# A change to a kernel

A Trainium2 kernel in raw Bass. Each change is traced through the code before it is run; then its result is given, and at the end why.

## The inputs

From the reference program:

~~~python
D_MODEL = 1024
BATCH = 1
SEQ = 256
DEPTH = 1
CHUNK = 64
NORM_EPS = 1e-5
SB_HEADS = 8
SB_HEAD_DIM = 64
SB_WIDTH = SB_HEADS * SB_HEAD_DIM
Q_BLOCK = 128
POOL_WINDOWS = (2, 4, 8, 16)
POOL_GROUPS = len(POOL_WINDOWS)
POOL_GROUP_DIM = 128
POOL_WIDTH = POOL_GROUPS * POOL_GROUP_DIM
MIX_WIDTH = SB_WIDTH + POOL_WIDTH
IN_PROJ_WIDTH = 3 * SB_WIDTH + POOL_WIDTH
N_EXPERTS = 32
TOP_K = 4
D_FF = D_MODEL
SWIGLU_LIMIT = 7.0
SWIGLU_ALPHA = 1.702
EXPERT_BLOCK = 256
kernel_name = "stickbreak_pool_hybrid_moe"
_drawn_inputs = setup_inputs
def setup_inputs(seed: int = 0) -> dict:
    key = jax.random.key(seed)
    ks = jax.random.split(key, 17)
    f32 = jnp.float32
    nrm = lambda k, shape, s: jax.random.normal(k, shape, f32) * s
    L = DEPTH
    return {
        "x": jax.random.normal(ks[0], (BATCH, SEQ, D_MODEL), f32),
        "norm1_g": 1.0 + nrm(ks[1], (L, D_MODEL), 0.02),
        "w_in": nrm(ks[2], (L, D_MODEL, IN_PROJ_WIDTH), D_MODEL ** -0.5),
        "sb_norm_g": 1.0 + nrm(ks[3], (L, SB_WIDTH), 0.02),
        "w_pool": nrm(ks[4], (L, POOL_GROUPS, POOL_GROUP_DIM, POOL_GROUP_DIM), POOL_GROUP_DIM ** -0.5),
        "pool_scale": 1.0 + nrm(ks[5], (L, POOL_GROUPS, POOL_GROUP_DIM), 0.02),
        "w_out": nrm(ks[6], (L, MIX_WIDTH, D_MODEL), MIX_WIDTH ** -0.5),
        "norm2_g": 1.0 + nrm(ks[7], (L, D_MODEL), 0.02),
        "w_router": nrm(ks[8], (L, D_MODEL, N_EXPERTS), D_MODEL ** -0.5),
        "b_router": nrm(ks[9], (L, N_EXPERTS), 0.01),
        "w_gate_up": nrm(ks[10], (L, N_EXPERTS, D_MODEL, 2 * D_FF), D_MODEL ** -0.5),
        "b_gate_up": nrm(ks[11], (L, N_EXPERTS, 2 * D_FF), 0.02),
        "w_down": nrm(ks[12], (L, N_EXPERTS, D_FF, D_MODEL), D_FF ** -0.5),
        "b_down": nrm(ks[13], (L, N_EXPERTS, D_MODEL), 0.02),
        "final_norm_g": 1.0 + nrm(ks[14], (D_MODEL,), 0.02),
    }
def setup_inputs(seed=0):
    import zlib
    import numpy as np
    out = dict(_drawn_inputs(seed))
    spreads = {}
    factors = {'b_router': 2.869, 'b_gate_up': 6.653, 'b_down': 7.547, 'final_norm_g': 2.869}
    for name, (base, spread) in spreads.items():
        noise = np.random.default_rng([zlib.crc32(name.encode()), seed]).standard_normal(out[name].shape)
        drawn = base * np.exp(spread * noise) if base else spread * noise
        out[name] = __import__('jax').numpy.asarray(drawn.astype(out[name].dtype))
    for name, factor in factors.items():
        out[name] = (out[name] * factor).astype(out[name].dtype)
    return out
~~~

## The kernel

This version passes the check below. Parts that the changes do not touch are left out, as marked.

~~~python
from contextlib import ExitStack
import concourse.bass as bass
from concourse import mybir
F32 = mybir.dt.float32
I32 = mybir.dt.int32
BF16 = mybir.dt.bfloat16
ALU = mybir.AluOpType
ACT = mybir.ActivationFunctionType
AX_X = mybir.AxisListType.X
P = 128
EPS = 1e-5
TOP_K = 4
# ... lines 13 to 18 left out
def build(nc, x, norm1_g, w_in, sb_norm_g, w_pool, pool_scale, w_out, norm2_g, w_router, b_router,
          w_gate_up, b_gate_up, w_down, b_down, final_norm_g, out):
    _, S, D = x.shape
    NIN = w_in.shape[2]
    _, NE, _, F2 = w_gate_up.shape
    F = F2 // 2
    SBW = sb_norm_g.shape[1]
    _, NG, GC, _ = w_pool.shape
    HD = 64
    TT = S // P
    KD = D // P
    KF = F // P
    NPAIR = SBW // P
    HALF = 512
    assert (S, D, F, NIN, NE, SBW, NG, GC) == (256, 1024, 1024, 2048, 32, 512, 4, 128)
    CHUNK = 2048
    RING = 16
    UP_CHUNKS = KD
    DOWN_CHUNKS = KF // 2
    PER_EXPERT = UP_CHUNKS + DOWN_CHUNKS
    BODY = 4
    PAIRS = 5
    FIRST = 2 + 2 * PAIRS
    NLOOP = (NE - FIRST) // BODY
    PER_PAIR, PER_BODY = 2 * PER_EXPERT, BODY * PER_EXPERT
    EXTRA = 6
    PLACES = RING + EXTRA
    FRONT, LATE = [12, 13, 14, 15, 0, 1], [RING + 4, RING + 5]
    BACK = [*range(2, 8), *range(RING, RING + 4), *range(8, 12)]
    ONCE, SIXTH, ONCE_PLACE = 7, 6, PLACES
    FIRST_PLACES = FRONT + [RING + 5, ONCE_PLACE] + BACK + LATE
    SHARED, LAST = 5, 11
    PAIR_PLACES = (FRONT + BACK + LATE)[0::2] + [(FRONT + BACK)[2 * SHARED]]
    ROUND_OF = (0, 1, 2, 3, 8, 9, 4, LAST)
    ROUND = [PAIR_PLACES[p] for p in ROUND_OF]
    QUAD = 4
    assert len(FIRST_PLACES) == PER_PAIR and sorted(ROUND) == list(range(0, RING, 2))
    assert PER_BODY % RING == 0 and UP_CHUNKS == 8 and DOWN_CHUNKS == 4 and (NE - FIRST) % BODY == 0
    def slot_of(n, stage="ring"):
        if stage == "first":
            return FIRST_PLACES[n]
        if stage in ("second", "pair"):
            return PAIR_PLACES[n // 2] + n % 2
        return ROUND[n // 2 % len(ROUND)] + n % 2
    SINGLE = range(20, 24)
    SINGLE_LOAD = 0
    FIRST_PAIR = [(r, c) for r in range(2) for c in range(UP_CHUNKS)]
    FIRST_PAIR += [(r, UP_CHUNKS + c) for r in range(2) for c in range(DOWN_CHUNKS)]
    def first_signals(pair, chunks=PER_PAIR):
        return sum(FIRST_PLACES[n] // 2 == pair for n in range(chunks)
                   if n not in (SIXTH, ONCE) and (n in SINGLE or n % 2 == 0))
    def pair_sem(p):
        return PAIR_PLACES[p & ~1 if p % 6 < UP_CHUNKS // 2 else p] // 2
    def pair_signal(p):
        return None if p % 6 < UP_CHUNKS // 2 and p % 2 else pair_sem(p)
    def pair_signals(pair, loads=LAST + 1):
        return sum(pair_signal(p) == pair for p in range(loads))
    def second_signals(pair, loads=LAST + 1):
        return (sum(PAIR_PLACES[p] // 2 == pair for p in range(loads))
                + (PAIR_PLACES[SINGLE_LOAD] // 2 == pair))
    def finer_signals(pair):
# ... lines 80 to 86 stand in the diff
        if stage == "pair":
            pair = pair_sem(n // 2)
            return (first_signals(pair) + second_signals(pair) + finer_signals(pair)
                    + pair_signals(pair, n // 2 + 1))
        if stage == "second":
            pair = PAIR_PLACES[n // 2] // 2
            return first_signals(pair) + second_signals(pair, n // 2 + 1)
# ... lines 94 to 108 stand in the diff
    LAST_LOADS += [(r, 8 + c, 36 + 4 * r + c) for r in range(2) for c in (0, 2)]
    LAST_SINGLE = 40
    rows = {
        "wgu": w_gate_up.rearrange("l e d f -> (l e d) f"),
        "wd": w_down.rearrange("l e f d -> (l e f) d"),
        "bgu": b_gate_up.rearrange("l e (r c) -> (l e) r c", c=HALF),
    }
    with ExitStack() as ctx:
        def sb(name, shape, dt=F32):
            return ctx.enter_context(nc.sbuf_tensor(name, shape, dt))
        def sem(name):
            return ctx.enter_context(nc.semaphore(name))
        ring = sb("ring", [P, RING * CHUNK])
# ... lines 122 to 125 left out
        WO_ROWS = (4, 6, 0, 2)
# ... lines 127 to 136 left out
        def part(lo, n, a=None):
# ... lines 138 to 150 left out
        gatec, upc = [part(1024 + HALF * i, HALF) for i in range(2)]
        hid1 = xT[:, 4:8, :]
        diag = [gatec[:, tt * P:(tt + 1) * P] for tt in range(TT)]
        wide = sb("wide", [P, D])
        ypair = wide[:]
        def ylast(r, half):
            c = HALF * (r ^ half)
            return wide[half * SLOTS:(half + 1) * SLOTS, c:c + HALF]
        hidT_all = wide[:].rearrange("p (a b) -> p a b", a=KF)
# ... lines 160 to 168 left out
        bias = sb("bias", [P, HALF])
        roots = bias[:, 0:S]
        spread = [bias[:, S + tt * P:S + (tt + 1) * P] for tt in range(TT)]
        row_of, sel = sb("row_of", [P, 2]), sb("sel", [P, P])
        vecs = sb("vecs", [16, P])
# ... lines 174 to 176 left out
        negtri, negones, before, headmean = [masks[:, P * i:P * (i + 1)] for i in range(4)]
# ... lines 178 to 185 left out
        gateT, bdown, fg = xT[:, 0:2, :], wrouter[:].rearrange("p k e -> p (k e)"), vecs[0:8, :]
# ... lines 187 to 197 left out
        bank = [acc[:, b // 2, (b % 2) * HALF:(b % 2 + 1) * HALF] for b in range(4)]
        bank += [ctx.enter_context(nc.psum_tensor(f"bank{i}", [P, HALF], F32)) for i in range(4, 8)]
        G1, SBG, PSC = vecT[:, 0:8], vecT[:, 8:12], vecT[:, 12:16]
        G2 = vecT[:, 16:24]
        def d_step(src, k):
            return src[:, k * P:(k + 1) * P]
        def by_steps(cols):
            return cols.rearrange("p (q s) -> p s q", s=QUAD)
        def step_cols(tt, lo, w):
            c, q = lo // HALF * HALF, lo % HALF // QUAD
# ... lines 208 to 214 stand in the diff
        wv_in, wu_in, wout_in = sem("wv_in"), sem("wu_in"), sem("wout_in")
# ... lines 216 to 222 stand in the diff
        out_done = sem("out_done")
        consts, ones_c, pool_c, iota_f, edge_c = map(sem, ("consts", "ones_c", "pool_c", "iota_f", "edge_c"))
        vec_t, vec_c, g1_c = sem("vec_t"), sem("vec_c"), sem("g1_c")
        warm = sem("warm")
        ssq, rtd, rinv, spread_ok, roots_ok, roots_c = map(
            sem, ("ssq", "rtd", "rinv", "spread_ok", "roots_ok", "roots_c"))
        tr, tr_c, tr_a, wrouter_c = map(sem, ("tr", "tr_c", "tr_a", "wrouter_c"))
        qk_ok, v_ok, u_ok, wo_half = map(sem, ("qk_ok", "v_ok", "u_ok", "wo_half"))
        q_c, k_c, v_c, v2_c, u_c = map(sem, ("q_c", "k_c", "v_c", "v2_c", "u_c"))
        win_add, win_out, mix_ok = map(sem, ("win_add", "win_out", "mix_ok"))
        z_ok, t1, t2, t3, l_add, l_ok, zc_ok, a_exp, a_ok, o_ok, o_c, sq_ok, ms_ok = map(
            sem, ("z_ok", "t1", "t2", "t3", "l_add", "l_ok", "zc_ok", "a_exp", "a_ok", "o_ok", "o_c",
                  "sq_ok", "ms_ok"))
        hs_rt, hs_inv, sbn = map(sem, ("hs_rt", "hs_inv", "sbn"))
        pool_ok, poolT_ok = sem("pool_ok"), sem("poolT_ok")
        wo_ok, x2_ok = sem("wo_ok"), sem("x2_ok")
        lp_ok, lp_c, g0_ok, x0_ok = map(sem, ("lp_ok", "lp_c", "g0_ok", "x0_ok"))
        lg_ok, lg_c, mx, ntop, t8, mr, mask_ok, ex_ok, exm_ok, den, gate_ok = map(
            sem, ("lg_ok", "lg_c", "mx", "ntop", "t8", "mr", "mask_ok", "ex_ok", "exm_ok", "den",
                  "gate_ok"))
        maskb_ok, rank_ok, rank_c, cnt_m, flag_ok, gtab_ok, gT_ok, gT_c, bd_ok = map(
            sem, ("maskb_ok", "rank_ok", "rank_c", "cnt_m", "flag_ok", "gtab_ok", "gT_ok", "gT_c",
                  "bd_ok"))
        pick_ok, info_ok, info_c, scat_ok, ga_ok, gb_ok, xa_ok, xb_ok = map(
            sem, ("pick_ok", "info_ok", "info_c", "scat_ok", "ga_ok", "gb_ok", "xa_ok", "xb_ok"))
        gc_ok, uc_ok, sig_ok, t_ok, h_ok, hT_ok, hT_c, y_lo, y_hi, comb_ok = map(
            sem, ("gc_ok", "uc_ok", "sig_ok", "t_ok", "h_ok", "hT_ok", "hT_c",
                  "y_lo", "y_hi", "comb_ok"))
        n_up, n_y, n_acc = map(sem, ("n_up", "n_y", "n_acc"))
        pre_ok, gain_c, y30, y31, *last_in = map(
            sem, ("pre_ok", "gain_c", "y30", "y31", "last_in0", "last_in1"))
        sum_ok, fsq, frt, finv, fmul, fin, fin_a = map(
            sem, ("sum_ok", "fsq", "frt", "finv", "fmul", "fin", "fin_a"))
        def once_half(gu):
            return wide[:] if gu == 0 else part(1024, 1024)
        def pair_place(slot):
            if slot >= RING + 4:
                return late[:]
            if slot >= RING:
                return part((slot - RING + 1) * CHUNK, 2 * CHUNK)
            return ring[:, slot * CHUNK:(slot + 2) * CHUNK]
        def quad_place(slot):
            if slot >= RING:
                return part(CHUNK, QUAD * CHUNK)
# ... lines 267 to 277 stand in the diff
        OUT_PARTS = [(0, 0, 0, HALF), (0, 1, HALF, HALF), (1, 2, 0, HALF), (1, 3, HALF, 2 * P),
                     (1, 7, HALF + 2 * P, 2 * P)]
        def head_rms(j):
            return xn[:, 0, S * j:S * (j + 1)]
        def rows_of(e, c, n):
            if c < UP_CHUNKS:
# ... lines 284 to 291 stand in the diff
            for tt in range(TT):
                sp.dma_start(xn[:, tt, :], x[0, tt * P:(tt + 1) * P, :]).then_inc(x_in[tt], 16)
            for k in range(KD):
                sp.dma_start(w_qk[:, k, :], w_in[0, k * P:(k + 1) * P, 0:2 * SBW]).then_inc(
                    wqk_in[k], 16)
            for w, col, done in ((w_v, 2 * SBW, wv_in), (w_u, 3 * SBW, wu_in)):
                for c in range(2):
                    sp.dma_start(w[:, 4 * c:4 * c + 4, :],
                                 w_in[0, c * HALF:(c + 1) * HALF, col:col + SBW].rearrange(
                                     "(k p) n -> p k n", p=P)).then_inc(done, 16)
            for c in range(4):
                row = WO_ROWS[c] * P
                sp.dma_start(w_o[:, 2 * c:2 * c + 2, :],
                             w_out[0, row:row + 2 * P, :].rearrange("(s p) n -> p s n", s=2)
                             ).then_inc(wout_in, 16)
            def load_two(e, c, s, done=None):
                src = rows_of(e, c, 2)
                dst = pair_place(s).rearrange("p (s f) -> p s f", s=src.shape[1])
                sp.dma_start(dst, src).then_inc(chunk_in[s // 2 if done is None else done], 16)
            def load_one(e, c, s, done=None):
                src = rows_of(e, c, 1)
                dst = place(s).rearrange("p (s f) -> p s f", s=src.shape[1])
                sp.dma_start(dst, src).then_inc(chunk_in[s // 2] if done is None else done, 16)
            def load_once(gu):
                sp.dma_start(once_half(gu).unsqueeze(1),
                             rows_of(*FIRST_PAIR[ONCE], 1)[:, :, gu * F:(gu + 1) * F]).then_inc(once_in, 16)
            def free_first(n):
                s = slot_of(n, "first")
# ... lines 320 to 325 left out
                elif s == RING:
# ... lines 327 to 329 left out
                elif s == RING + 2:
# ... lines 331 to 335 left out
                elif s == RING + 4:
                    sp.wait_ge(ssq, 10)
            def chunk(n):
                return FIRST_PAIR[n]
            def load_pair(e, p, done=None):
                load_two(e + p // 6, p % 6 * 2, PAIR_PLACES[p], done)
            def first_loads():
                load_one(*chunk(SIXTH), RING + 5, six_in)
# ... lines 344 to 349 stand in the diff
                    load_one(*chunk(n), slot_of(n, "first"))
                sp.wait_ge(lg_ok, 2)
                load_once(1)
                for h in range(2):
                    sp.wait_ge(chunks_used, h + 1)
                    load_one(2, h, PAIR_PLACES[0] + h)
                for p in range(1, LAST):
                    sp.wait_ge(chunks_used, 1 + max(n for n in range(PER_PAIR)
                                                    if FIRST_PLACES[n] // 2 == PAIR_PLACES[p] // 2))
                    load_pair(2, p)
                    if p == 2:
                        sp.wait_ge(chunks_used, SIXTH + 1)
                        load_one(*chunk(23), RING + 5)
            def pair_loads(e, finer=False):
                for p in range(LAST + 1):
                    up = p % 6 < UP_CHUNKS // 2
                    if up and p % 2 == 0 and not finer:
                        continue
                    sp.wait_ge(chunks_used, e * PER_EXPERT + (2 * p + 2))
                    if p == SHARED:
                        load_pair(e, LAST)
                    elif p == LAST:
                        load_pair(e + 2, SHARED)
                    elif up and not finer:
                        load_four(e + 2 + p // 6, p % 6 * 2 - 2, PAIR_PLACES[p - 1])
# ... lines 375 to 382 stand in the diff
                    sp.wait_ge(chunks_used, e * PER_EXPERT + 2 * j + 2)
                    load_two(FIRST, 2 * j, ROUND[j], ROUND[j & ~1] // 2)
                sp.wait_ge(chunks_used, e * PER_EXPERT + 10)
                load_two(FIRST + 1, 0, ROUND[6])
                sp.wait_ge(chunks_used, e * PER_EXPERT + 2 * SHARED + 2)
# ... lines 388 to 407 stand in the diff
                pair_loads(i * 2 + 4)
            ring_loads()
            for r in range(1, BODY):
                load_expert(FIRST + r, r * PER_EXPERT, max(0, RING - PER_EXPERT) if r == 1 else 0)
            with sp.Fori(0, NLOOP - 2) as i:
                for r in range(BODY):
                    load_expert(i * BODY + (FIRST + BODY + r), r * PER_EXPERT)
            base = NE - BODY
            for r in range(2):
                load_expert(base + r, r * PER_EXPERT, 0, r * PER_EXPERT >= LAST_FINE)
            base *= PER_EXPERT
            for r, c, m in LAST_LOADS:
                if m is None:
                    load_two(base // PER_EXPERT + 2 + r, c, RING + c - QUAD)
                elif m < LAST_SINGLE:
                    sp.wait_ge(chunks_used, base + m + 2 - RING)
                    load_two(base // PER_EXPERT + 2 + r, c, slot_of(m))
                else:
                    for n in range(2):
                        sp.wait_ge(chunks_used, base + m + n + 1 - RING)
                        src = rows_of(NE - 1, c + n, 1)
                        dst = place(slot_of(m) + n).rearrange("p (s f) -> p s f", s=src.shape[1])
                        sp.dma_start(dst, src).then_inc(
                            last_in[(m - LAST_SINGLE) // 2] if n else chunk_in[slot_of(m) // 2], 16)
# ... lines 432 to 434 left out
            sp.dma_start(out[0, P:2 * P, HALF:D], xn[:, 1, HALF:D]).then_inc(out_done, 16)
            sp.wait_ge(out_done, 48)
        @block.gpsimd
        def _(pool):
# ... lines 439 to 462 left out
            for gr in range(NG):
                pool.wait_ge(u_c, gr // 2 + 1)
                src = uT[:, gr, :]
                for lev in range(gr + 1):
                    w = 1 << lev
                    if n >= 1:
                        pool.wait_ge(win_add, n)
                    if lev == 0 and gr >= 1:
                        pool.wait_ge(mix_ok, gr)
                    dst = win[lev % 2]
                    g.tensor_tensor(dst[:, 16:16 + S], src[:, 16:16 + S], src[:, 16 - w:16 - w + S],
# ... lines 474 to 486 stand in the diff
            for tt in range(TT):
                act.wait_ge(tr, 2 * tt + 2)
                for k in range(4):
                    a.activation(hT[:, 4 + k, tt * P:(tt + 1) * P],
                                 bank[5 + 2 * tt][:, k * P:(k + 1) * P], ACT.Copy,
                                 scale=G1[:, 4 + k:5 + k]).then_inc(tr_a, 1)
            for tt in range(TT):
# ... lines 494 to 496 left out
                a.activation(stat[:, 2 + tt:3 + tt], stat[:, tt:tt + 1], ACT.Sqrt, scale=1.0 / D,
                             bias=epsc[:]).then_inc(rtd, 1)
            act.dma_start(wpool[:], w_pool[0].rearrange("g c d -> c g d")).then_inc(wpool_in, 16)
            act.dma_start(wrouter[:].rearrange("p (c s) e -> p c s e", s=4), w_router[0].rearrange(
                "(c p s) e -> p c s e", p=P, s=4)).then_inc(
# ... lines 502 to 508 stand in the diff
                for hf in range(2):
                    cols = slice(hf * HALF, (hf + 1) * HALF)
                    a.activation(step_cols(tt, hf * HALF, HALF), by_steps(xn[:, tt, cols]), ACT.Copy).then_inc(ssq, 1)
            def softplus_exp(j):
                t = lw[j % 2]
# ... lines 514 to 520 left out
            def softplus_log(j):
                t = lw[j % 2]
                act.wait_ge(t2, j + 1)
                a.activation(t[:], t[:], ACT.Ln, bias=1.0).then_inc(t3, 1)
# ... lines 525 to 542 left out
            def head_root(j):
                act.wait_ge(ms_ok, j + 1)
                lo = 0 if j >= 2 else S
                a.activation(head_rms(j), bank[4 + j % 2][:, lo:lo + S], ACT.Sqrt,
                             bias=epsc[:]).then_inc(hs_rt, 1)
# ... lines 548 to 563 left out
            head_root(1)
            pooled_out(0)
            weights_exp(2)
            weights_exp(3)
            square_out(2)
            pooled_out(1)
# ... lines 570 to 578 stand in the diff
            a.activation(stat[:, 6:7], stat[:, 4:5], ACT.Sqrt, scale=1.0 / D, bias=epsc[:]).then_inc(rtd, 1)
            act.wait_ge(x2_ok, 3)
            a.activation(xn[:, 1, 0:HALF], xres[:, 1, 0:HALF], ACT.Square,
                         accum_out=stat[:, 5:6]).then_inc(ssq, 1)
            act.wait_ge(ssq, 8)
            a.activation(stat[:, 9:10], stat[:, 5:6], ACT.Copy, scale=1.0 / D, bias=EPS).then_inc(ssq, 1)
# ... lines 585 to 588 left out
            a.activation(xn[:, 1, HALF:D], xres[:, 1, HALF:D], ACT.Square,
                         accum_out=stat[:, 8:9]).then_inc(ssq, 1)
            act.wait_ge(ssq, 10)
            a.activation(stat[:, 7:8], stat[:, 8:9], ACT.Sqrt, scale=1.0 / D,
                         bias=stat[:, 9:10]).then_inc(rtd, 1)
            for tt in range(TT):
                act.wait_ge(ntop, tt + 1)
                a.activation(ex[:, tt, :], lg[:, tt, 0:NE], ACT.Exp,
                             bias=negtop[:, tt:tt + 1]).then_inc(ex_ok, 1)
# ... lines 598 to 603 left out
            def last_gains():
                for c in range(2):
                    act.wait_ge(gain_ok, c + 1)
                    a.activation(fgrow[:, c * HALF:(c + 1) * HALF], (BY, BU)[c][:], ACT.Copy).then_inc(
# ... lines 608 to 611 left out
            def fast_hidden(e, dst=hidT):
                act.wait_ge(hT_ok, e + 1)
                a.activation(dst, BG[:].rearrange("p (j t) -> p j t", j=4), ACT.Copy).then_inc(hT_c, 1)
            def rows_out(used, r):
                act.wait_ge(chunks_used, used)
                lo = (r % 2) * SLOTS
                a.activation(ypair[lo:lo + SLOTS, 0:HALF], BY[0:SLOTS, :], ACT.Copy).then_inc(y_lo, 1)
            def fast_expert(e, r, gains=False):
# ... lines 620 to 623 left out
                rows_out((e + 1) * PER_EXPERT, r)
            with act.If(crowded):
# ... lines 626 to 636 left out
                def swap(n):
                    act.dma_start(place(RING + 4).rearrange("p (s f) -> p s f", s=1 if n == ONCE else 2),
                                  rows_of(*FIRST_PAIR[n], 1)).then_inc(swap_in, 16)
                act.wait_ge(chunk_in[(RING + 4) // 2], 16)
# ... lines 641 to 648 left out
            with act.Else():
# ... lines 650 to 654 left out
                rows_out(2 * UP_CHUNKS + DOWN_CHUNKS, 0)
                rows_out(2 * PER_EXPERT, 1)
# ... lines 657 to 667 left out
                act.wait_ge(chunks_used, NE * PER_EXPERT - DOWN_CHUNKS)
                a.activation(ylast(0, 0), BY[0:SLOTS, :], ACT.Copy).then_inc(y30, 1)
                act.wait_ge(chunks_used, NE * PER_EXPERT)
                a.activation(ylast(1, 0), BM[0:SLOTS, :], ACT.Copy).then_inc(y31, 1)
            for tt in range(TT):
# ... lines 673 to 678 left out
                a.activation(stat[:, 10 + tt:11 + tt], stat[:, 8 + tt:9 + tt], ACT.Sqrt,
                             scale=1.0 / D, bias=epsc[:]).then_inc(frt, 1)
            act.wait_ge(finv, 2)
            a.activation(xn[:, 1, 0:HALF], xres[:, 1, 0:HALF], ACT.Copy,
                         scale=stat[:, 11:12]).then_inc(fin_a, 1)
            act.wait_ge(fin_a, 1)
            act.dma_start(out[0, P:2 * P, 0:HALF], xn[:, 1, 0:HALF]).then_inc(out_done, 16)
        @block.vector
        def _(dve):
# ... lines 688 to 708 left out
            def choose_bias(e):
                return v.tensor_scalar(sel[:].rearrange("p (a b) -> p a b", a=2),
                                       row_of[:].unsqueeze(2).to_broadcast([P, 2, SLOTS]),
                                       iota[:, bass.ds(e, 1)], None, ALU.is_equal).then_inc(sel_ok, 1)
# ... lines 713 to 749 left out
            def frames_out(b):
                dve.wait_ge(u_ok, b + 1)
                v.tensor_tensor(uT[:, 2 * b:2 * b + 2, 16:16 + S],
                                bank[6 + b][:].rearrange("p (a t) -> p a t", a=2), roots2,
                                ALU.mult).then_inc(u_c, 1)
# ... lines 755 to 777 left out
            def pool_mix(g):
                w = win[g % 2]
                dve.wait_ge(win_add, (g + 1) * (g + 2) // 2)
                v.tensor_tensor(w[:, 16:32], w[:, 16:32], edge[:, g, :], ALU.mult).then_inc(win_out, 1)
                dve.wait_ge(win_out, g + 1)
                v.scalar_tensor_tensor(out=uT[:, g, 16:16 + S], in0=w[:, 16:16 + S],
# ... lines 784 to 790 stand in the diff
            dve.wait_ge(consts, 5)
            v.tensor_copy(before_b[:], before[:]).then_inc(wrouter_c, 1)
            v.reduce_sum(stack[:], ident[:].rearrange("p (a e) -> p e a", a=4), AX_X).then_inc(
                wrouter_c, 1)
            dve.wait_ge(edge_c, 14)
            softplus_head(0)
# ... lines 797 to 822 left out
            def residual(n):
                tt, b, lo, w = OUT_PARTS[n]
                dve.wait_ge(wo_ok, max(1, n))
                rows = step_cols(tt, lo, w)
                v.tensor_tensor(rows, rows, by_steps(bank[b][:, 0:w]), ALU.add).then_inc(x2_ok, 1)
# ... lines 828 to 877 left out
            def pick_rows(q, dst=pick):
                v.tensor_tensor(
                    dst.rearrange("p a (r s) -> p a r s", r=2),
                    iota[:, 1:SLOTS + 1].unsqueeze(1).unsqueeze(1).to_broadcast([P, TT, 2, SLOTS]),
                    rank[:, :, bass.ds(2 * q, 2)].unsqueeze(3).to_broadcast([P, TT, 2, SLOTS]),
# ... lines 883 to 908 left out
            def gathered(q, kh, ready, done, src=BM):
                dve.wait_ge(ready, q + 1)
                v.tensor_tensor(xT[:, 4 * kh:4 * kh + 4, :],
                                src[:].rearrange("p (k t) -> p k t", k=4),
# ... lines 913 to 926 left out
            def gathered_first(k, n, src, ready, nth, done):
                dve.wait_ge(ready, nth)
                lo = k % 4 * P
                v.tensor_tensor(xT[:, k:k + n, :],
                                src[:, lo:lo + n * P].rearrange("p (k t) -> p k t", k=n),
# ... lines 932 to 970 left out
            def add_x2():
                dve.wait_ge(bd_ok, 8)
                for tt in range(TT):
                    for hf in range(2):
                        b = by_steps(bank[2 * tt + hf])
                        v.tensor_tensor(b, b, step_cols(tt, hf * HALF, HALF), ALU.add).then_inc(
                            pre_ok, 1)
            def rows_out(e, r, used=None):
                dve.wait_ge(chunks_used, (e + 1) * PER_EXPERT if used is None else used)
                lo = (r % 2) * SLOTS
                v.tensor_copy(ypair[lo:lo + SLOTS, HALF:D], BY[SLOTS:P, :]).then_inc(y_hi, 1)
            def clamped(e, used):
                swiglu(e + 1, (chunks_used, used), BG, BU, gc_ok, uc_ok, sig_ok, t_ok, h_ok)
            def pair_before_last():
# ... lines 985 to 995 left out
                clamped(e, e * PER_EXPERT + UP_CHUNKS)
# ... lines 997 to 1008 left out
                clamped(e, e * PER_EXPERT + UP_CHUNKS)
# ... lines 1010 to 1013 left out
            def last_pair():
                used = (NE - 2) * PER_EXPERT + UP_CHUNKS
                clamped(NE - 2, used)
                choose_bias(NE - 1)
                used += UP_CHUNKS
                clamped(NE - 1, used)
                dve.wait_ge(chunks_used, used + DOWN_CHUNKS)
                v.tensor_copy(ylast(0, 1), BY[SLOTS:P, :]).then_inc(y30, 1)
                dve.wait_ge(chunks_used, used + 2 * DOWN_CHUNKS)
                v.tensor_copy(ylast(1, 1), BM[SLOTS:P, :]).then_inc(y31, 1)
            def first_pair():
                pick_rows(1)
                swiglu(1, (chunks_used, UP_CHUNKS), BG, BU, gc_ok, uc_ok, sig_ok, t_ok, h_ok)
# ... lines 1027 to 1031 left out
                dve.wait_ge(chunks_used, UP_CHUNKS + 2)
                gate_rows()
                swiglu(2, (chunks_used, 2 * UP_CHUNKS), bank[0], bank[1], gc_ok, uc_ok, sig_ok, t_ok, h_ok)
                choose_bias(2)
                dve.wait_ge(bd_ok, 8)
                rows_out(0, 0, 2 * UP_CHUNKS + DOWN_CHUNKS)
# ... lines 1038 to 1041 left out
            def fast_pair(q):
                pick_rows(q + 1)
                swiglu(2 * q + 1, (chunks_used, q * (2 * PER_EXPERT) + UP_CHUNKS), BG, BU, gc_ok, uc_ok, sig_ok, t_ok, h_ok)
# ... lines 1045 to 1051 left out
                swiglu(2 * q + 2, (chunks_used, q * (2 * PER_EXPERT) + (PER_EXPERT + UP_CHUNKS)), BG, BU, gc_ok, uc_ok, sig_ok, t_ok, h_ok)
# ... lines 1053 to 1056 left out
            with dve.If(crowded):
# ... lines 1058 to 1062 left out
                for tt in range(TT):
                    for dst, lo, n in ((many[0], 0, 4), (many[1], 4, 2), (many[2], 6, 2)):
                        kh, k = lo // 4, lo % 4
                        dve.wait_ge(tr, 10 + 2 * tt + kh)
                        v.tensor_tensor(
                            dst[:, :, tt * P:(tt + 1) * P],
# ... lines 1069 to 1072 left out
                for tt in range(TT):
                    for hf in range(2):
                        rows = step_cols(tt, hf * HALF, HALF)
                        v.tensor_tensor(rows, rows, by_steps(bank[2 * tt + hf]), ALU.add).then_inc(n_acc, 1)
                with dve.Fori(0, NE) as e:
                    for tt in range(TT):
# ... lines 1079 to 1086 left out
                        for hf in range(2):
                            rows = step_cols(tt, hf * HALF, HALF)
                            v.scalar_tensor_tensor(
                                out=rows, in0=by_steps(bank[5 + hf][:]), scalar=gate[:, tt, bass.ds(e, 1)],
                                in1=rows, op0=ALU.mult, op1=ALU.add).then_inc(n_acc, 1)
                dve.wait_ge(n_acc, 4 * NE + 4)
                for tt in range(TT):
                    v.tensor_copy(acc[:, tt, :].rearrange("p (c q s) -> p c s q", c=2, s=QUAD),
                                  xres[:, tt, :].rearrange("p (c s q) -> p c s q", c=2, s=QUAD)).then_inc(
# ... lines 1096 to 1112 left out
            v.tensor_tensor(xres[:, 1, 0:HALF], bank[2], fgrow[:, 0:HALF], ALU.mult).then_inc(fmul, 1)
# ... lines 1114 to 1117 left out
            v.scalar_tensor_tensor(out=xn[:, 1, HALF:D], in0=bank[3], scalar=stat[:, 11:12],
                                   in1=fgrow[:, HALF:D], op0=ALU.mult, op1=ALU.mult).then_inc(fin, 1)
        @block.tensor
        def _(pe):
            t = nc.tensor
            def mm(o, l, r, start=False, stop=False):
                return t.matmul(o, l, r, start=start, stop=stop, skip_group_check=True)
            def keep_warm(n):
                for _ in range(n):
                    mm(bank[3][:], ones[:], ones[:].unsqueeze(1).to_broadcast([P, 4, P]), start=True)
            pe.wait_ge(ones_c, 1)
# ... lines 1129 to 1136 stand in the diff
                    for k in range(4):
                        m = t.transpose(bank[4 + 2 * tt + kh][:, k * P:(k + 1) * P],
                                        d_step(src[:, tt, :], 4 * kh + k), ident[:])
                    m.then_inc(tr, 1)
            def spread_roots():
                pe.wait_ge(spread_ok, 2)
# ... lines 1143 to 1145 left out
            pe.wait_ge(vecs_in[0], 16)
            t.transpose(bank[0][:, 0:8], vecs[0:8, :], ident[0:8, 0:8]).then_inc(vec_t, 1)
# ... lines 1148 to 1319 left out
            turn_last(4, 4, 2)
            turn_last(5, 6, 2)
            logits((2, 3))
            pe.wait_ge(tr_c, 3)
            logits((4, 5))
            pe.wait_ge(tr_c, 4)
# ... lines 1326 to 1332 stand in the diff
            pe.wait_ge(maskb_ok, 1)
            mm(bank[2][:, 0:2 * NE], before_b[:], mask_b[:].rearrange("p a e -> p (a e)"), start=True)
            mm(bank[2][:, NE:2 * NE], ones[:], mask_b[:, 0, :])
            mm(bank[2][:, 2 * NE:3 * NE], ones[:], mask_b[:, 0, :])
            mm(bank[2][:, 2 * NE:3 * NE], ones[:], mask_b[:, 1, :], stop=True).then_inc(rank_ok, 1)
            def slot_info(q, rows01=pick):
                for tt in range(TT):
                    m = mm(BM[:, 0:3], rows01[:, tt, :], gtab[:, tt, bass.ds(q, 1), :].rearrange(
# ... lines 1341 to 1352 left out
            def gather_first(lo, n, dst, done, used=0):
                for k in range(lo, lo + n):
                    for tt in range(TT):
                        m = mm(dst[:, k % 4 * P:(k % 4 + 1) * P], d_step(xres[:, tt, :], k),
                               pick[:, tt, :], start=(k == lo and tt == 0),
                               stop=(k == lo + n - 1 and tt == 1))
                        if used and k == lo and tt == 0:
                            m.then_inc(chunks_used, used)
# ... lines 1361 to 1365 left out
            def add_b_down():
                pe.wait_ge(bdown_in, 64)
                for n, (tt, r) in enumerate(((0, 0), (0, 2), (1, 1), (1, 3), (1, 0), (1, 2), (0, 1), (0, 3))):
                    rows = slice(32 * r, 32 * (r + 1))
                    if n == 4:
                        pe.wait_ge(bd_ok, 4)
                    mm(acc[:, tt, 2 * P * r:2 * P * (r + 1)], gateT[rows, tt, :], bdown[rows, :],
                       start=(n < 4)).then_inc(bd_ok, 1)
            def chunk_wait(i, m, stage):
                slot = slot_of(m, stage)
# ... lines 1376 to 1379 left out
                elif stage in ("first", "second"):
                    pe.wait_ge(chunk_in[slot // 2], 16 * loads_of(m, stage))
                elif stage == "pair":
                    pair = pair_sem(m // 2)
                    pe.wait_ge(chunk_in[pair], i * (16 * pair_signals(pair)) + 16 * loads_of(m, stage))
                elif stage == "end":
                    pair = ring_pair(m) if m < LAST_FINE else slot // 2
                    pe.wait_ge(chunk_in[pair], 16 * last_signals(pair, m))
                else:
                    pair = ring_pair(m)
                    pe.wait_ge(chunk_in[pair], i * (16 * ring_signals(pair)) + 16 * loads_of(m, stage))
                return slot
            ring_at = {(r, c + n): m if m is None else m + n for r, c, m in LAST_LOADS
                       for n in range(2)}
            def last_signals(pair, m):
                sent = [ring_signal(n) if n < LAST_FINE else slot_of(n) // 2 for n in range(0, min(m + 1, 24), 2)]
                sent += [slot_of(n) // 2 for r, c, n in LAST_LOADS if n is not None and n <= m]
                return signals(pair) + (NLOOP - 1) * ring_signals(pair) + sent.count(pair)
            def last_slot(r, c):
                m = ring_at[r, c]
                if m is None:
                    pair = (RING + c - QUAD) // 2
                    pe.wait_ge(chunk_in[pair], 16 * (signals(pair) + 1))
                    return RING + c - QUAD
                if m > LAST_SINGLE and m % 2:
                    pe.wait_ge(last_in[(m - LAST_SINGLE) // 2], 16)
                    return slot_of(m)
                pair = slot_of(m) // 2
                pe.wait_ge(chunk_in[pair], 16 * last_signals(pair, m))
                return slot_of(m)
            def combine(q, wait_x2=False):
# ... lines 1411 to 1415 left out
                for tt in range(TT):
                    for hf in range(2):
                        m = mm(bank[2 * tt + hf][:], scat[:, tt * P:(tt + 1) * P],
                               ypair[:, hf * HALF:(hf + 1) * HALF])
                m.then_inc(comb_ok, 1)
            EARLY = 1
            def up_step(i, n, stage, k, cols, banks=(BG, BU)):
                slot = chunk_wait(i, n, stage)
                for gu, b in enumerate(banks):
                    for hf in range(2):
                        m = mm(b[hf * SLOTS:(hf + 1) * SLOTS, :], xT[:, k, cols],
                               up_w(slot, gu, hf), stop=(k == KD - 1))
                return m
            pe.wait_ge(x0_ok, 1)
            for k in range(EARLY):
                up_step(0, k, "first", k, slice(0, SLOTS))
# ... lines 1432 to 1445 left out
            def first_pair():
                first = [slice(0, SLOTS), slice(SLOTS, 2 * SLOTS)]
                gather_first(2, 2, bank[1], ga_ok, EARLY)
                pe.wait_ge(x0_ok, 2)
                for k in range(EARLY, KD):
# ... lines 1451 to 1459 left out
                    up_step(0, k, "first", k, first[0]).then_inc(chunks_used, 1)
# ... lines 1461 to 1463 left out
                for k in range(KD):
# ... lines 1465 to 1473 left out
                    up_step(0, UP_CHUNKS + k, "first", k, first[1], bank[0:2]).then_inc(chunks_used, 1)
                pe.wait_ge(hT_c, 1)
                for c in range(DOWN_CHUNKS):
                    if c == 2:
                        turn_hidden(1)
                    down_step(c, chunk_wait(0, 2 * UP_CHUNKS + c, "first"))
# ... lines 1480 to 1486 left out
                for c in range(DOWN_CHUNKS):
                    if c == 2:
                        gather(1, 1, xa_ok, gb_ok)
                    down_step(c, chunk_wait(0, 2 * UP_CHUNKS + DOWN_CHUNKS + c, "first"), hid1)
            def down_step(c, slot, src=hidT, dst=BY):
                for s in range(2):
                    f = 2 * c + s
                    half, j = f // 4, f % 4
                    for hf in range(2):
                        m = mm(dst[hf * SLOTS:(hf + 1) * SLOTS, :],
                               src[:, j, half * SLOTS:(half + 1) * SLOTS], down_w(slot, s, hf),
                               start=(f == 0), stop=(f == KF - 1))
                m.then_inc(chunks_used, 1)
# ... lines 1500 to 1523 left out
            def last_pair():
                e = NE - 2
                def up(r):
                    for k in range(KD):
                        slot = last_slot(r, k)
                        for gu, b in ((0, BG), (1, BU)):
                            for hf in range(2):
                                m = mm(b[hf * SLOTS:(hf + 1) * SLOTS, :],
                                       xT[:, k, r * SLOTS:(r + 1) * SLOTS], up_w(slot, gu, hf),
                                       stop=(k == KD - 1))
                        m.then_inc(chunks_used, 1)
# ... lines 1535 to 1547 left out
                for c in range(DOWN_CHUNKS):
                    if c == 2:
                        turn_hidden(e + 1)
                    down_step(c, last_slot(0, UP_CHUNKS + c))
                pe.wait_ge(info_c, NE // 2)
                pe.wait_ge(hT_c, e + 2)
                for c in range(DOWN_CHUNKS):
                    if c == 2:
                        combine_one(0, (0,))
                    down_step(c, last_slot(1, UP_CHUNKS + c), hid31, BM)
                combine_one(0, (1,))
                combine_one(1)
            def fast_expert(i, r, q, stage, last=False):
                e = q * 2 + r % 2
                m0 = r * PER_EXPERT
                cols = slice((r % 2) * SLOTS, (r % 2 + 1) * SLOTS)
                halves = stage in ("second", "pair") and r == 0
# ... lines 1565 to 1571 left out
                for k in range(KD):
                    if halves and k == 4:
                        pe.wait_ge(xb_ok, q + 1)
                    up_step(i, m0 + k, stage, k, cols).then_inc(chunks_used, 1)
# ... lines 1576 to 1594 left out
                for c in range(DOWN_CHUNKS):
                    down_step(c, chunk_wait(i, m0 + UP_CHUNKS + c, stage))
# ... lines 1597 to 1610 left out
            with pe.Else():
# ... lines 1612 to 1624 left out
                def all_tokens(i, r, stage, last=False):
                    e = {"first": r, "second": 2 + r, "pair": i * 2 + (4 + r)}.get(stage, i * BODY + (FIRST + r))
                    m0 = r * PER_EXPERT
                    def at(c):
                        if stage == "first":
# ... lines 1630 to 1633 left out
                            slot = chunk_wait(i, n, stage)
# ... lines 1635 to 1637 left out
                        return last_slot(r - 2, c) if last else chunk_wait(i, m0 + c, stage)
                    used = (0, UP_CHUNKS)[r] if stage == "first" else PER_EXPERT
                    pe.wait_ge(sel_ok, e + 1)
                    for tt in range(TT):
                        for b in range(4):
# ... lines 1643 to 1646 left out
                            if used and tt == 0 and b == 0:
                                m.then_inc(chunks_used, used)
                        for k in range(KD):
                            slot = at(k)
# ... lines 1651 to 1665 left out
                        for f in range(KF):
                            slot = at(UP_CHUNKS + f // 2)
                            for hf in range(2):
                                m = mm(bank[5 + hf][:], hidT_all[:, f, :], down_w(slot, f % 2, hf),
                                       start=(f == 0), stop=(f == KF - 1))
                                if stage == "first" and r == 1 and tt == 1 and f == 0 and hf == 0:
                                    m.then_inc(chunks_used, PER_EXPERT - UP_CHUNKS)
# ... lines 1673 to 1689 left out
def kernel(**inputs):
# ... lines 1691 to 1701 left out
    shape = tuple(inputs["x"].shape)
# ... lines 1703 to 1706 left out
~~~

## The check

Each version is built for the chip and then run in the instruction-level simulator with its race detector on. The run must end, and the outputs must be finite and agree with the reference within bounds. A version can fail by a data race, a semaphore race, a deadlock, NaN or inf, wrong values, a read of memory that it has not written, or a refusal by the build. The simulator fills memory that was never written with NaN and refuses most reads of bytes that still belong to an earlier tile. The race detector takes semaphore waits and drains, with what follows from them, as order. Queue order serves between TensorE's matmuls and transposes, except in the row-tile case below; on another engine it does not order a compute instruction's write after an earlier compute instruction's read, whatever the distance. It also counts as data races, when nothing orders them, two engines on one PSUM bank and 32-partition quadrant, reads included; two matmuls from different row tiles of one tiling mode into one bank and quadrant; and two Pool instructions in which different Q7 cores both read or both write the same 16 partitions, the cores being counted from each operand's start partition. A wait on an engine's compute instruction covers its earlier compute instructions. Most reads of SBUF or PSUM bytes last written under another tensor's name are refused, padding included.

## Change 1, to the kernel above

~~~diff
--- before.py
+++ after.py
@@ -80,7 +80,7 @@
         return sum(pair_sem(p) == pair for p in range(LAST) if pair_signal(p) is None)
     def signals(pair):
         return (first_signals(pair) + second_signals(pair) + finer_signals(pair)
-                + (PAIRS - 1) * pair_signals(pair) + sum(ROUND[j] // 2 == pair for j in (0, 2, 6)))
+                + (PAIRS - 1) * pair_signals(pair) + sum(ROUND[j] // 2 == pair for j in (0, 2, 4, 6)))
     def loads_of(n, stage):
         if stage == "first":
             return first_signals(slot_of(n, stage) // 2, (n | 1) + 1)
@@ -94,15 +94,11 @@
         pair = ring_pair(n)
         return signals(pair) + sum(ring_signal(m) == pair for m in range(0, n + 1, 2))
     def ring_signal(m):
-        slot = slot_of(m)
-        c = m % PER_EXPERT
-        if c < UP_CHUNKS:
-            return slot // QUAD * 2 if c % QUAD == 0 else None
-        return slot // 2
+        return ring_pair(m) if m % QUAD == 0 else None
     def ring_signals(pair):
         return sum(ring_signal(m) == pair for m in range(0, PER_BODY, 2))
     def ring_pair(m):
-        return slot_of(m) // QUAD * 2 if m % PER_EXPERT < UP_CHUNKS else slot_of(m) // 2
+        return slot_of(m) // QUAD * 2
     LAST_FINE = PER_EXPERT
     LAST_LOADS = [(0, c, 24 + c) for c in range(0, 8, 2)]
     LAST_LOADS += [(1, c, 32 + c if c < 4 else None) for c in range(0, 8, 2)]
@@ -208,7 +204,7 @@
             return xres[:, tt, c:c + HALF].rearrange("p (s q) -> p s q", s=QUAD)[:, :, q:q + w // QUAD]
         BG, BU, BY, BM = bank[4], bank[5], bank[6], bank[7]
         x_in = [sem(f"x_in{i}") for i in range(TT)]
-        vecs_in = [sem(f"vecs_in{i}") for i in range(4)]
+        vecs_in = [sem(f"vecs_in{i}") for i in range(3)]
         wpool_in, wrouter_in, brow_in, bdown_in, fg_in = map(
             sem, ("wpool_in", "wrouter_in", "brow_in", "bdown_in", "fg_in"))
         wqk_in = [sem(f"wqk_in{i}") for i in range(8)]
@@ -216,7 +212,7 @@
         six_in, once_in, swap_in = map(sem, ("six_in", "once_in", "swap_in"))
         chunk_in = [sem(f"chunk_in{i}") for i in range(PLACES // 2)]
         pickr_ok, diag_ok, lg_s = map(sem, ("pickr_ok", "diag_ok", "lg_s"))
-        bias_in = sem("bias_in")
+        bias_in, bias_c = sem("bias_in"), sem("bias_c")
         chunks_used = sem("chunks_used")
         gain_ok = sem("gain_ok")
         row_c, sel_ok = sem("row_c"), sem("sel_ok")
@@ -267,11 +263,11 @@
             return ring[:, slot * CHUNK:(slot + QUAD) * CHUNK]
         def place(slot):
             return pair_place(slot & ~1)[:, (slot % 2) * CHUNK:(slot % 2 + 1) * CHUNK]
+        def halves_of(row):
+            return row.rearrange("p (q h j) -> p h q j", h=2, j=4)
         def up_w(slot, gu, half):
-            if slot == ONCE_PLACE:
-                return once_half(gu)[:, half * HALF:(half + 1) * HALF]
-            lo = gu * F + half * HALF
-            return place(slot)[:, lo:lo + HALF]
+            row = once_half(gu) if slot == ONCE_PLACE else place(slot)[:, gu * F:(gu + 1) * F]
+            return halves_of(row)[:, half]
         def down_w(slot, s, half):
             lo = s * D + half * HALF
             return place(slot)[:, lo:lo + HALF]
@@ -284,8 +280,8 @@
                 src = rows["wgu"][bass.ds(e * D + (c // 4) * 4 * P, 4 * P), :]
                 return src.rearrange("(p s) f -> p s f", s=4)[:, c % 4:c % 4 + n, :]
             c -= UP_CHUNKS
-            src = rows["wd"][bass.ds(e * F + (c // 2) * 4 * P, 4 * P), :]
-            return src.rearrange("(p s) f -> p s f", s=4)[:, 2 * (c % 2):2 * (c % 2) + 2 * n, :]
+            src = rows["wd"][bass.ds(e * F, F), :]
+            return src.rearrange("(p s) f -> p s f", s=KF)[:, 2 * c:2 * c + 2 * n, :]
         block = ctx.enter_context(nc.Block())
         @block.sync
         def _(sp):
@@ -344,6 +340,7 @@
                 for n in (0, 2, 4, *range(8, 20, 2)):
                     free_first(n)
                     load_two(*chunk(n), slot_of(n, "first"))
+                sp.wait_ge(bias_c, 4)
                 load_once(0)
                 for n in (20, 21, 22):
                     free_first(n)
@@ -375,8 +372,9 @@
                     else:
                         load_pair(e + 2, p, pair_sem(p))
             def load_four(e, c, s):
-                dst = quad_place(s).rearrange("p (s f) -> p s f", s=QUAD)
-                sp.dma_start(dst, rows_of(e, c, QUAD)).then_inc(chunk_in[s // 2], 16)
+                src = rows_of(e, c, QUAD)
+                dst = quad_place(s).rearrange("p (s f) -> p s f", s=src.shape[1])
+                sp.dma_start(dst, src).then_inc(chunk_in[s // 2], 16)
             def ring_loads():
                 e = FIRST - 2
                 for j in range(4):
@@ -388,20 +386,17 @@
                 load_pair(e, LAST)
                 for j in (4, 5):
                     sp.wait_ge(chunks_used, e * PER_EXPERT + 2 * ROUND_OF[j] + 2)
-                    load_two(FIRST, 2 * j, ROUND[j])
+                    load_two(FIRST, 2 * j, ROUND[j], ROUND[4] // 2)
                 sp.wait_ge(chunks_used, e * PER_EXPERT + PER_PAIR)
                 load_two(FIRST + 1, 2, ROUND[7], ROUND[6] // 2)
             def load_expert(e, m0, begun=0, finer=False):
-                for c in range(begun, UP_CHUNKS, 2 if finer else QUAD):
+                for c in range(begun, PER_EXPERT, 2 if finer else QUAD):
                     if finer:
                         sp.wait_ge(chunks_used, e * PER_EXPERT + (c + 2) - RING)
                         load_two(e, c, slot_of(m0 + c))
                         continue
                     sp.wait_ge(chunks_used, e * PER_EXPERT + (c + QUAD) - RING)
                     load_four(e, c, slot_of(m0 + c))
-                for c in range(UP_CHUNKS, PER_EXPERT, 2):
-                    sp.wait_ge(chunks_used, e * PER_EXPERT + (c + 2) - RING)
-                    load_two(e, c, slot_of(m0 + c))
             first_loads()
             pair_loads(2, True)
             with sp.Fori(0, PAIRS - 2) as i:
@@ -474,13 +469,22 @@
                                     ALU.add).then_inc(win_add, 1)
                     n += 1
                     src = dst
+            pool.wait_ge(bias_in, 64)
+            pool.wait_ge(u_c, 2)
+            pool.wait_ge(win_add, n)
+            for r in range(4):
+                if r:
+                    pool.wait_ge(bias_c, r)
+                rows32 = slice(32 * r, 32 * (r + 1))
+                g.tensor_copy(bias[rows32, :].rearrange("p (q j) -> p q j", j=4),
+                              halves_of(wide[rows32, :])[:, r % 2]).then_inc(bias_c, 1)
         @block.scalar
         def _(act):
             a = nc.scalar
             for i, (src, lo, n) in enumerate(((norm1_g, 0, 8), (sb_norm_g, 8, 4),
                                               (pool_scale, 12, 4))):
                 v = src[0, :, :] if len(src.shape) == 3 else src.rearrange("l (r c) -> (l r) c", c=P)
-                act.dma_start(vecs[lo:lo + n, :], v).then_inc(vecs_in[i], 16)
+                act.dma_start(vecs[lo:lo + n, :], v).then_inc(vecs_in[min(i, 1)], 16)
             act.wait_ge(edge_c, 3)
             a.activation(stat[:, 15:16], epsc[:], ACT.Sqrt).then_inc(warm, 1)
             act.wait_ge(vec_c, 1)
@@ -502,7 +506,10 @@
                 wrouter_in, 16)
             act.dma_start(brow[:], b_router.broadcast_to([P, NE])).then_inc(brow_in, 16)
             act.dma_start(G2.rearrange("p (c s) -> p c s", s=QUAD), norm2_g[0].rearrange(
-                "(c p s) -> p c s", p=P, s=QUAD)).then_inc(vecs_in[3], 16)
+                "(c p s) -> p c s", p=P, s=QUAD)).then_inc(vecs_in[2], 16)
+            for r in range(4):
+                act.dma_start(wide[32 * r:32 * (r + 1), :].rearrange("p (r c) -> p r c", r=2),
+                              rows["bgu"][:, r // 2 * 2:r // 2 * 2 + 2, :]).then_inc(bias_in, 16)
             act.wait_ge(vec_t, 2)
             act.dma_start(fg, final_norm_g.rearrange("(r c) -> r c", c=P)).then_inc(fg_in, 16)
             for tt in range(TT):
@@ -570,9 +577,6 @@
             square_out(3)
             head_root(2)
             head_root(3)
-            act.wait_ge(u_c, 2)
-            for r in range(4):
-                act.dma_start(bias[32 * r:32 * (r + 1), :], rows["bgu"][:, r, :]).then_inc(bias_in, 16)
             act.wait_ge(x2_ok, 2)
             a.activation(xn[:, 0, :], xres[:, 0, :], ACT.Square, accum_out=stat[:, 4:5]).then_inc(ssq, 1)
             act.wait_ge(ssq, 7)
@@ -784,7 +788,7 @@
                                        scalar=1.0 / WINDOWS[g], in1=uT[:, g, 16:16 + S],
                                        op0=ALU.mult, op1=ALU.subtract).then_inc(mix_ok, 1)
             dve.wait_ge(vec_c, 2)
-            dve.wait_ge(vecs_in[3], 16)
+            dve.wait_ge(vecs_in[2], 16)
             dve.wait_ge(wrouter_in, 16)
             v.tensor_tensor(wrouter[:], wrouter[:], G2.unsqueeze(2).to_broadcast([P, KD, NE]),
                             ALU.mult).then_inc(wrouter_c, 1)
@@ -1129,8 +1133,7 @@
             keep_warm(8)
             pe.wait_ge(consts, 5)
             def turn_vecs():
-                pe.wait_ge(vecs_in[1], 16)
-                pe.wait_ge(vecs_in[2], 16)
+                pe.wait_ge(vecs_in[1], 32)
                 t.transpose(bank[6][:, S:S + 16], vecs[:], ident[0:16, 0:16]).then_inc(vec_t, 1)
             def turn(src, tt, halves=(0, 1)):
                 for kh in halves:
@@ -1326,7 +1329,7 @@
             logits((6, 7)).then_inc(lg_ok, 1)
             def add_bias(b, lo):
                 mm(b[:], sel[lo:lo + 64, :], bias[lo:lo + 64, :], start=True)
-            pe.wait_ge(bias_in, 64)
+            pe.wait_ge(bias_c, 4)
             pe.wait_ge(sel_ok, 1)
             add_bias(BG, 0)
             keep_warm(1)
~~~

### Trace

1. The hunks, in order.
- `signals`: index 4 added to the `ROUND[j]` sum; `chunk_in` counts.
- `ring_signal`, `ring_pair`: down chunks now signal per quad.
- `vecs_in` shrinks from 4 to 3.
- New semaphore `bias_c`.
- `halves_of`, `up_w`: gate/up columns taken as `q*8+h*4+j`.
- `rows_of`: `w_down` rows as `p*8+s`.
- `first_loads`: `sp.wait_ge(bias_c, 4)` before `load_once(0)`, which writes `wide`.
- `load_four`: `dst` shaped from `src`.
- `ring_loads`: j=4,5 both increment `chunk_in[ROUND[4] // 2]`.
- `load_expert`: one loop over 12 chunks.
- Pool: four copies from `wide` to `bias`.
- ACT: vector loads share `vecs_in[1]`; G2 on `vecs_in[2]`; four DMAs into `wide`; old DMAs into `bias` and `act.wait_ge(u_c, 2)` removed.
- DVE waits on `vecs_in[2]`; PE waits on `vecs_in[1], 32` and `bias_c, 4`.

2. Tables. `PAIR_PLACES = [12,14,0,2,4,6,16,18,8,10,20,6]`. `ROUND_OF` gives `ROUND = [12,14,0,2,8,10,4,6]`. For m = 0,4,8,12 the slots are 12,0,8,4, so `ring_pair` gives 6,0,4,2, repeating every 16. All quads start at a multiple of 4 inside the 16-slot ring.

3. `ring_loads` increments. j=0,1 go to pair 6, j=2,3 to pair 0, j=4,5 to pair 4, and the two loads of `FIRST + 1` to pair 2. Each pair gets two increments. `signals` counts one per pair, and `loads_of` adds the `ring_signal` at m=0,4,8,12, which makes two. For chunks 8 to 11 PE waits `signals(4) + 1`, the full count of both loads. An intermediate value is never waited on for them.

4. Was j=4 uncounted before? Earlier slot 8 had one load counted by `ring_signal(8)`, and slot 10 one on pair 5. Now pair 4 has two, so the added index is needed, and pair 5 drops out of the ring. `ring_signals` is 3 for each of pairs 6,0,4,2: 12 quads per body of 48 chunks.

5. `load_expert` by hand. r=1, `begun` = 4: c=4 (m=16, slot 12), c=8 (m=20, slot 0). r=2: m=24,28,32. r=3: m=36,40,44. With m=0 to 15 from `ring_loads`, every chunk is covered. The wait for global chunk g is `g + 4 - 16`, meaning chunks up to g-13 are used; the quad overwrites g-16 to g-13. PE reaching that count already waited on the previous increment of that pair, so two quad loads never fly on one semaphore. PE needs only chunks loaded earlier, so no cycle forms.

6. Trip counts. `NLOOP` = 5. SP loads body 0 (experts 12-15), three loop trips (16-27), then the end stage from 28. `last_signals` uses `(NLOOP - 1) * ring_signals` = four bodies, consistent.

7. End stage. Expert 28: quads m=0,4,8 on pairs 6,0,4; `sent` holds 6,None,0,None,4,None. Expert 29, finer: m=12..22 on slots 4,6,12,14,0,2, pairs 2,3,6,7,0,1; `sent` uses `slot_of(n) // 2`. For odd pairs the term `ring_signals` is now 0, and the ring sends nothing there. `LAST_LOADS` m=24 uses slot 8, pair 4: count `signals(4) + 12 + 2`. m=26 uses slot 10, pair 5: `signals(5) + 1`; `ROUND[j] // 2` for j in 0,2,4,6 never equals 5. Both match the increments.

8. `load_four` for down. c=8 gives c=0, n=4: slice `0:8`, src `[128, 8, 1024]`, 8192 elements; the quad is 4×2048 = 8192, split by s=8. `load_two`: c=2 gives `4:8`. `load_one`: c=3 gives `6:8`. For up, `src.shape[1]` is 4 as before. Shapes agree.

9. Hidden-unit mapping. Chunk c, sub-row s of `down_w` holds row `p*8 + f`, f = 2c+s. `down_step` pairs it with `src[:, j, half*SLOTS:...]`, `half, j = f // 4, f % 4`. Before, that row was `512*half + 4p + j`, and BG half `half` column `4p+j` held that unit. After, `halves_of(row)[:, h]` column `4q+j` holds unit `8q+4h+j`; with q=p this is `8p+f`. The transposes in `turn_hidden` are left out and unchanged, so the position map carries over and the pairing holds. The crowded branch uses the same `up_w` and `down_w`. The moving operand becomes `[128,128,4]`, 512 elements in SBUF, partitions from dim 0 only.

10. Bias values. Block r of `bias` formerly held `b_gate_up[:, 512r:512r+512]`. Now `wide` block r gets 1024 columns, gate for r=0,1 and up for r=2,3; src `[32,2,512]` matches the dst. The copy takes `h = r % 2`, so column `4q+j` holds unit `8q+4h+j`, as in step 9. All 128×1024 elements of `wide` are written before the Pool reads, under the name `wide`.

11. Who else touches `wide` early? `ypair`, `ylast`, `hidT_all` belong to the expert phase; `load_once(0)` is closed by `sp.wait_ge(bias_c, 4)`. `sb` allocates it separately. Any earlier use would sit in left-out lines. The four DMAs write disjoint partitions, and `pool.wait_ge(bias_in, 64)` takes the full count. `swap` writes `place(RING + 4)`, not `wide`.

12. Overwrite of `roots` and `spread`, which alias `bias`. The old DMAs waited on `u_c, 2`; the Pool has `pool.wait_ge(u_c, 2)`. `frames_out(1)` reads `roots2` and makes the second increment; a wait on a DVE compute instruction covers its earlier compute ones. The old position on ACT also followed waits such as `ms_ok`. A reader of `roots` on another engine, or on DVE after `frames_out(1)`, would lose that cover. `q_c`, `k_c`, `v_c`, `v2_c` increments are left out. PE reads `spread` in `spread_roots` before the u matmuls behind `u_ok`. The printed lines show no uncovered reader.

13. Pool neighbours. The Trainium skill, "GPSIMD Engine Reference", says consecutive Pool instructions are no barrier between cores. Counted from the start partition, each copy uses cores 0-1, on disjoint 32-partition ranges. `pool.wait_ge(win_add, n)` orders the first copy after the last add (n = 10), and `pool.wait_ge(bias_c, r)` chains the rest. Operands are fp32 SBUF with equal start partitions 0,32,64,96, legal for an engine without PSUM access.

14. Deadlock? SP stalls on `bias_c, 4`. That needs `bias_in` (ACT DMAs, early), `u_c` and `mix_ok` (DVE, mixer phase). These depend on `w_in` loads issued by SP before `first_loads`. Chunks 20-22 and `load_once` feed only the experts. PE waits on `bias_c` after the logits, long after pooling.

15. Removed `act.wait_ge(u_c, 2)`: the next ACT instruction writes `xn[:, 0, :]` behind `x2_ok, 2`, raised by DVE `residual`, later than `frames_out`. It is covered.

16. `vecs_in`. Index 0 gets 16, index 1 gets 32 from two DMAs, waited at 32; index 2 gets G2 alone. A leftover wait on `vecs_in[1], 16` would be a semaphore race; none is printed. Net semaphore count is unchanged.

17. Weighing. Counts, layouts and waits agree on every printed line. The riskiest new access is the Pool write into `bias` over `roots` and `spread`, closed by `pool.wait_ge(u_c, 2)`; next is `load_once(0)` over `wide`, closed by `sp.wait_ge(bias_c, 4)`. A data race from an unseen reader is the residual risk. The forecast is a pass.

Verdict before the run: it passes the check (chance of passing: 77 in 100).

### Result

The version passed the check. It also gave the right result on a Trainium2 chip.

## Why change 1 passed

A near version failed with a data race:

~~~text
RaceCondition: Serialization hazard (Pool instruction with Q7 core 2 reading SBUF partitions 32-47 then Pool instruction with Q7 core 0 reading SBUF partitions 32-47): the earlier instruction is Pool instruction #28 and engine Pool is only synchronized with Pool instructions through #27 when the current instruction issues; two Q7 cores both reading, or both writing, the same 16 SBUF partitions at the same time can corrupt data and hang the Pool engine (seen on trn2 hardware). Make the Pool engine wait for the earlier instruction's completion before it issues the current one.
Earlier instruction:
[cut]
~~~

From that version to this one:

~~~diff
--- before.py
+++ after.py
@@ -472,5 +472,8 @@
             pool.wait_ge(bias_in, 64)
             pool.wait_ge(u_c, 2)
+            pool.wait_ge(win_add, n)
             for r in range(4):
+                if r:
+                    pool.wait_ge(bias_c, r)
                 rows32 = slice(32 * r, 32 * (r + 1))
                 g.tensor_copy(bias[rows32, :].rearrange("p (q j) -> p q j", j=4),
~~~

The tightest place is the four new Pool copies, `g.tensor_copy(bias[rows32, :]...)`, issued behind the window adds. The deciding rule comes from the check and the message: two Pool instructions in which different Q7 cores both read the same 16 partitions need a wait between them, with cores counted from the operand's start partition. Different tensors do not help.

An add over 128 partitions reads 32-47 with core 2. The copy for r=1 starts at partition 32 and reads 32-47 with core 0. The pair is likely the last add (#28) and that copy. The last add waits on `win_add` at 9, which fits "through #27". Earlier adds all start at partition 0 and are chained by `win_add`.

`pool.wait_ge(win_add, n)`, with n = 1+2+3+4 = 10, puts every copy after the last add. `pool.wait_ge(bias_c, r)` also covers it for r=1, since a wait on an engine's compute instruction covers its earlier compute instructions. Either line alone: not run.

On trn2 this hazard has been seen to corrupt data and hang the engine, as the message says. The near version on a chip: not run.

The trace in hindsight. Step 13 decided the risk that the near version shows: it counted cores from the start partition and named both waits. It did not name the pair, likely the last add against the r=1 copy, and it cited the skill's read-after-write warning where the message concerns two reads. Step 17 ranked the write over `roots` and `spread` first and omitted this hazard.

Steps 9 (`turn_hidden`), 11 (early users of `wide`), 12 (readers of `roots`, order of `spread_roots`) and 15 (`residual` after `frames_out`) rested on left-out lines. The pass settles their outcome, though not the order of the unseen lines: no unseen reader raced, and the `8p+f` pairing gave right values, on the chip too.

To carry over. When a change adds a Pool instruction whose operands start at a partition other than 0, count its Q7 cores from that start and compare them with earlier Pool instructions not yet waited on. If different cores both read or both write the same 16 partitions, even of different tensors, look for the wait that separates them.
